# A change to a kernel

A Trainium2 kernel in raw Bass. Each change is traced through the code before it is run; then its result is given, and at the end why.

## The inputs

From the reference program:

~~~python
D_MODEL = 1024
BATCH = 1
SEQ = 512
DEPTH = 2
N_MIXERS = 3
GRID_W = 64
EPS = 1e-6
N_HEADS = 16
HEAD_DIM = D_MODEL // N_HEADS
N_KV_HEADS = 4
Q_BLOCK = 128
ROPE_THETA = 10000.0
HY_ORDER = 2
HY_EMB_DIM = 33
HY_FILTER_WIDTH = 64
HY_FAST_DECAY = 0.3
HY_SLOW_DECAY = 1.5
HY_TARGET = 1e-2
S5_GROUP = 16
S5_GROUPS = D_MODEL // S5_GROUP
S5_STATE = 64
S5_DT_MIN = 1e-3
S5_DT_MAX = 1e-1
D_FF = 2816
DEPTH_2 = 1
HEAD_DIM_2 = 64
N_HEADS_SWA = D_MODEL // (2 * HEAD_DIM_2)
N_KV_SWA = max(1, N_HEADS_SWA // 4)
N_HEADS_FOX = D_MODEL // (2 * HEAD_DIM_2)
WINDOW = 128
BLOCK = 128
D_FF_2 = ((8 * D_MODEL // 3 + 127) // 128) * 128
CONV_WIDTH = 3
NEG = -1e30
Q_A = N_HEADS_SWA * HEAD_DIM_2
KV_A = N_KV_SWA * HEAD_DIM_2
Q_B = N_HEADS_FOX * HEAD_DIM_2
F_B = N_HEADS_FOX
D_IN = Q_A + 2 * KV_A + 3 * Q_B + F_B
D_MIX = Q_A + Q_B
_drawn_inputs = setup_inputs
def setup_inputs(seed=0):
    out = dict(first_inputs(seed))
    for name, value in second_inputs(seed + 1).items():
        if name != "x":
            out[name + "_2"] = value
    return out
def setup_inputs(seed=0):
    import zlib
    import numpy as np
    out = dict(_drawn_inputs(seed))
    spreads = {}
    factors = {'norm1_g': 4.119,
     'norm2_g': 6.176,
     'final_g': 2.676,
     'attn_q_gain': 8.0,
     'attn_k_gain': 8.0,
     'hy_conv_b': 4.703,
     'hy_f_b1': 4.968,
     'hy_f_b2': 3.024,
     'hy_f_freq': 8.0,
     'ffn_conv_b': 8.0,
     'g_attn_2': 6.253,
     'sinks_2': 198.89,
     'g_mlp_2': 3.548,
     'conv_b_2': 8.0}
    for name, (base, spread) in spreads.items():
        noise = np.random.default_rng([zlib.crc32(name.encode()), seed]).standard_normal(out[name].shape)
        drawn = base * np.exp(spread * noise) if base else spread * noise
        out[name] = __import__('jax').numpy.asarray(drawn.astype(out[name].dtype))
    for name, factor in factors.items():
        out[name] = (out[name] * factor).astype(out[name].dtype)
    return out
~~~

## The kernel

This version passes the check below. Parts that the changes do not touch are left out, as marked.

~~~python
import math
import concourse.bass as bass
import numpy as np
from concourse import mybir
from concourse.alu_op_type import AluOpType as ALU
F32 = mybir.dt.float32
F32R = mybir.dt.float32r
ACT = mybir.ActivationFunctionType
AX = mybir.AxisListType
P = 128
L = 512
D = 1024
KT = D // P
LT = L // P
FF = 2816
FT = FF // P
FH = FT // 2
EPS = 1e-6
HD = 64
HEADS = 16
KV_HEADS = 4
SWA_HEADS = 8
# ... lines 23 to 27 left out
GRID_W = 64
# ... lines 29 to 46 left out
COL = {}
_at = 0
for _name, _n in VECTORS:
    COL[_name] = _at
# ... lines 51 to 54 left out
def shape_constants():
# ... lines 56 to 74 left out
    col = (tok % GRID_W).astype(np.float32)[:, None] * inv
# ... lines 76 to 98 left out
def build_program(nc, A, C, out):
# ... lines 100 to 103 left out
    UNIT = 2 * KT * P
# ... lines 105 to 107 left out
    AREA = LO0 + 2 * UNIT * 4
# ... lines 109 to 115 left out
    def region(start, *wanted):
        made = []
        for name, shape, dt in wanted:
            made.append(at(name, start, shape, dt))
            start += (sizeof(shape) + 31) // 32 * 32
# ... lines 121 to 127 stand in the diff
        ("silu_c", [P, 2, KT], F32), ("head_mean", [P, 2], F32), ("swap_m", [P, P], F32),
# ... lines 129 to 135 stand in the diff
    raw = [at(f"w_raw{i}", RAW0 + i * UNIT * 4, [P, UNIT]) for i in range(2)]
    whi = [at(f"w_hi{i}", HI0 + i * UNIT * 4, [P, UNIT], F32R) for i in range(2)]
# ... lines 138 to 140 left out
    bank = [nc.alloc_psum_tensor(f"bank{i}", [P, 512], F32) for i in range(8)]
    spectra = nc.dram_tensor("spectra", (ORDERS, NCH, P, LT, 2, CH), F32).ap()
    sum_f, dif_f = region(X0, ("sum_f", [P, LT, 512], F32), ("dif_f", [P, LT, 512], F32))
# ... lines 144 to 151 left out
    assert HI0 + 29184 + sizeof([P, PT_TILES, P]) <= AREA
    tk_h, tk_l, sum_h, sum_l, dif_h, dif_l = region(
        AREA, ("tk_h", [P, 2, LT, 512], F32R), ("tk_l", [P, 2, LT, 512], F32R),
        ("sum_h", [P, LT, 512], F32R), ("sum_l", [P, LT, 512], F32R),
        ("dif_h", [P, LT, 512], F32R), ("dif_l", [P, LT, 512], F32R))
    assert AREA + 65536 <= ADA0
    arg, turns = region(AREA + 32768, ("sin_arg", [FW, L], F32), ("sin_turns", [FW, L], F32))
    x_rows = at("x_rows", HH0, [P, LT, D])
# ... lines 160 to 165 stand in the diff
    qh, kh, vh, rope, qsq, qf, qt = region(
        AREA, ("q_heads", [HD, HEADS, L], F32), ("k_heads", [HD, KV_HEADS, L], F32),
        ("v_rows", [P, LT, KV_HEADS * HD], F32), ("rope_sb", [P, 2, L], F32),
        ("q_sq", [P, 2, 512], F32), ("q_f", [P, 2, 512], F32), ("q_t", [P, 2, 512], F32))
    rx, = region(AREA + 61440, ("head_factors", [P, 2, 512], F32))
    assert AREA + 65536 <= ADA0
    probs1, = region(AREA + 45056, ("probs1", [P, 2, 512], F32))
    probsT1, = region(AREA + 49152, ("probsT1", [P, 2, LT, 512], F32))
# ... lines 174 to 182 left out
    z_h = at("z_hi", AREA + KT * L * 4, [P, KT, L], F32R)
    z_l = at("z_lo", AREA + 2 * KT * L * 4, [P, KT, L], F32R)
# ... lines 185 to 196 left out
    def sem(name):
        return nc.alloc_semaphore(name)
    def sems(prefix, names):
        return {n: sem(f"{prefix}_{n}") for n in names.split()}
    raw_in = [sem("raw_in0"), sem("raw_in1")]
    raw_done, hi_done, used = sem("raw_done"), sem("hi_done"), sem("units_used")
    ada_in = [sem("ada_in0"), sem("ada_in1")]
    ada_st, ada_mm, ada_ev = sem("ada_steps"), sem("ada_sums"), sem("ada_mods")
    ada_ro, ada_sd, ada_tr = sem("ada_rows_out"), sem("ada_spread"), sem("ada_turned")
# ... lines 206 to 213 stand in the diff
        for dst, src in parts(raw[r % 2]):
            sp.dma_start(dst, src).then_inc(raw_in[r % 2], 16)
# ... lines 216 to 260 left out
    def cols2(w, c0, it_step, it, c1=None):
        src = w.rearrange("(k p) n -> p k n", p=P)
# ... lines 263 to 271 left out
        src = w[half * FH * P:(half + 1) * FH * P, :].rearrange("(k p) n -> p k n", p=P)
# ... lines 273 to 280 left out
    def col(name, i):
        return vec[:, COL[name] + i:COL[name] + i + 1]
# ... lines 283 to 286 left out
    def tile_of(t, i, it, step, sl=slice(None)):
# ... lines 288 to 293 left out
    def ada_load_one(pool, T, c, it):
        if c >= 2:
            pool.wait_ge(ada_st, 9 * T + c + 2 * it)
        elif T:
            pool.wait_ge(ada_st, 9 * T - 1 + c)
        pool.dma_start(ada_raw[c % 2][:], ada_source(T, c, it)).then_inc(ada_in[c % 2], 16)
# ... lines 300 to 302 left out
    def ada_load_rest(pool, T, norm=None):
        if norm:
            norm.pool_zero(pool)
        with pool.Fori(0, KT // 2 - 1) as it:
            for c in range(2):
                ada_load_one(pool, T, 2 + c, it)
                if norm:
                    norm.pool_square(pool, c, it)
# ... lines 311 to 341 left out
    def ada_mods(dve, T):
        dve.wait_ge(ada_tr, T + 1)
        b, h = T // 2, T % 2
        bias = COL["ada_b"] + T * 3 * KT if T < 4 else COL["b_ada_2"] + h * 3 * KT
# ... lines 346 to 353 left out
    for name, n in VECTORS:
# ... lines 355 to 358 left out
        done = 0
# ... lines 360 to 376 left out
        src = C[table][part].rearrange("(t p) k -> p t k", p=P)
# ... lines 378 to 382 left out
        for dst, src in FIRST[:3]:
            sp.dma_start(dst, src).then_inc(prep["small"], 16)
        for dst, src in FILT:
# ... lines 386 to 388 left out
        for dst, src in vec_pieces:
            sp.dma_start(dst, src).then_inc(prep["vecs"], 16)
    def prep_act(act):
        for dst, src in FIRST[3:]:
            act.dma_start(dst, src).then_inc(prep["small"], 16)
        for dst, src in SMALL:
# ... lines 395 to 460 left out
    def filt_mm(pe, n):
# ... lines 462 to 468 left out
        ins.then_inc(fl["fb"], 1)
    def norm_mm(pe, n):
        pe.wait_ge(fl["fa"], n + 1)
        if n >= LT and n % LT == 0:
            pe.wait_ge(fl["nrec"], 2 * (n // LT))
# ... lines 474 to 476 left out
        ins.then_inc(fl["nmm"], 1)
    def norm_row_mm(pe, g):
        pe.wait_ge(fl["nrec"], 2 * g + 2)
        if g:
            pe.wait_ge(fl["nrow"], g)
        for b in range(4):
            ins = nc.tensor.transpose(bank[6][:, b * P:(b + 1) * P], nrm_cols[:, b:b + 1].broadcast_to([P, P]), ident[:])
        ins.then_inc(fl["nbt"], 1)
    def spectra_mm(pe, g, part, k):
        e = 8 * g + 4 * part + k
        if e >= 2:
            pe.wait_ge(fl["ev"], e - 1)
        src = ((sum_h, sum_l), (dif_h, dif_l))[part]
        for t in range(LT):
            if k == 0:
                pe.wait_ge(fl["mlo" if part else "plo"], LT * g + t + 1)
# ... lines 493 to 496 left out
    def filter_pe(pe):
# ... lines 498 to 506 left out
        for g in range(GROUPS):
            for part in range(2):
                for k in range(LT):
# ... lines 510 to 513 left out
                    if nxt is not None and g + 1 < GROUPS:
                        filt_mm(pe, LT * (g + 1) + nxt)
                    for t in {(0, 3): [0], (1, 0): [1], (1, 1): [2], (1, 2): [3]}.get((part, k), []):
# ... lines 517 to 524 stand in the diff
            if n >= 2:
                dve.wait_ge(fl["pm"], n - 1)
                dve.wait_ge(fl["as_"], n - 1)
            dec = decay[:, t, (g % 2) * 512:(g % 2) * 512 + 512]
# ... lines 529 to 537 stand in the diff
            dve.wait_ge(fl["as_"], n + 1)
            if n >= 2:
                dve.wait_ge(fl["nmm"], n - 1)
            nc.vector.tensor_tensor(asum[:, n % 2], afwd[:], abwd[:], ALU.add).then_inc(fl["fa"], 1)
        def lo(n, part):
            dve.wait_ge(fl["mhi" if part else "phi"], n + 1)
            src, h, l_ = ((sum_f, sum_h, sum_l), (dif_f, dif_h, dif_l))[part]
            nc.vector.tensor_tensor(l_[:, n % LT], src[:, n % LT], h[:, n % LT].bitcast(F32), ALU.subtract)\
              .then_inc(fl["mlo" if part else "plo"], 1)
        def rec(g):
            dve.wait_ge(fl["nmm"], LT * (g + 1))
            nc.vector.reciprocal(nrm_cols[:], bank[7][:, 0:4]).then_inc(fl["nrec"], 1)
            dve.wait_ge(fl["nrec"], 2 * g + 1)
            nc.vector.tensor_scalar(nrm_cols[:], nrm_cols[:], 1.0 / L, None, ALU.mult).then_inc(fl["nrec"], 1)
        def ev(g, part, k):
            e = 8 * g + 4 * part + k
            dve.wait_ge(fl["sp"], e + 1)
            dve.wait_ge(fl["nrow"], g + 1)
            if e >= 2:
                dve.wait_ge(fl_st[e % 2], 16 * (e // 2))
            nc.vector.tensor_tensor(spec_out[:, e % 2], bank[4 + e % 2][:], rn_row[:], ALU.mult).then_inc(fl["ev"], 1)
# ... lines 559 to 604 left out
    def filter_act(act):
# ... lines 606 to 623 left out
        for g in range(GROUPS):
            for t in range(LT):
                hi(LT * g + t, 1)
            act.wait_ge(fl["nbt"], g + 1)
            if g:
                act.wait_ge(fl["ev"], 8 * g)
            nc.scalar.activation(rn_row[:], bank[6][:], ACT.Copy).then_inc(fl["nrow"], 1)
# ... lines 631 to 635 left out
    def filter_pool(pool):
        for n in range(GROUPS * LT):
            t = n % LT
            pool.wait_ge(fl["fbused"], n + 1)
            if n >= LT:
                pool.wait_ge(fl["plo"], n - LT + 1)
                pool.wait_ge(fl["mlo"], n - LT + 1)
            nc.gpsimd.tensor_tensor(sum_f[:, t], fwd[:, n % 2], bwd[:, n % 2], ALU.add)
            nc.gpsimd.tensor_tensor(dif_f[:, t], fwd[:, n % 2], bwd[:, n % 2], ALU.subtract).then_inc(fl["pm"], 1)
# ... lines 645 to 647 left out
    def filter_sp(sp):
        for e in range(8 * GROUPS):
            g, part, k = e // 8, e // 4 % 2, e % 4
            o, dh = divmod(g, 2)
            sp.wait_ge(fl["ev"], e + 1)
            sp.dma_start(spectra[o, 2 * dh:2 * dh + 2, :, k, part, :].rearrange("q p c -> p q c"),
                         spec_out[:, e % 2].rearrange("p (q c) -> p q c", q=2)).then_inc(fl_st[e % 2], 16)
    def xload_sp(sp):
        sp.wait_ge(fl["fbused"], GROUPS * LT)
        sp.dma_start(x_rows[:], A["x"][0].rearrange("(t p) d -> p t d", p=P)).then_inc(xs["in"], 16)
    def xload_pe(pe):
        pe.wait_ge(xs["in"], 16)
        for k in range(KT):
            if k >= 4:
                pe.wait_ge(xs["ev"], k - 3)
# ... lines 663 to 665 left out
    def xload_act(act, norm):
        act.wait_ge(fl["plo"], GROUPS * LT)
        act.wait_ge(fl["mlo"], GROUPS * LT)
        for k in range(KT):
            act.wait_ge(xs["pe"], k + 1)
            nc.scalar.activation(x[:, k], bank[k % 4][:], ACT.Copy).then_inc(xs["ev"], 1)
            norm.square(act, k)
            if k == 3:
# ... lines 674 to 679 stand in the diff
    norm_count = {"norms": 0, "modulated": 0}
    class Norm:
        def __init__(self, ready, scale, shift, mods, nxt=None):
            self.s = norm_sems
            self.late = (ring[nxt][0] + 1, ring[nxt][1] + 1, ring[nxt][2]) if nxt else None
            self.ready, self.scale, self.shift, self.mods = ready, scale, shift, mods
            self.a, self.b, self.m = KT * norm_count["norms"], norm_count["norms"], KT * norm_count["modulated"]
            self.ac0, self.pq0 = ADDS * self.b, EARLY * (self.b - 1)
            self.sq0 = EARLY + 2 * self.b
            norm_count["norms"] += 1
            norm_count["modulated"] += shift is not None
            self.done = (norm_sems["lo"], self.a)
        def square(self, act, t):
            act.wait_ge(self.ready[0], self.ready[1] + t + 1)
            if self.b == 0 and t >= 2:
                act.wait_ge(self.s["ac"], t)
            elif t == KT - 1:
                act.wait_ge(self.s["ac"], self.ac0 + ADDS)
            nc.scalar.activation(nsq[:, t % 2], x[:, t], ACT.Square).then_inc(self.s["sq"], 1)
        def act(self, act):
            for t in range(EARLY, KT):
                self.square(act, t)
            self.factors_act(act)
        def factors_act(self, act):
            s = self.s
            act.preload_act_table(ACT.Sqrt)
# ... lines 706 to 711 stand in the diff
            if self.shift is not None:
                for t in range(KT):
                    act.wait_ge(s["t1"], self.m + t + 1)
                    nc.scalar.activation(hh[:, t], nt1[:, t % 2], ACT.Identity, bias=self.shift(t)).then_inc(s["hi"], 1)
        def add_squares(self, eng):
            s = self.s
            nc.vector.memset(nacc[:], 0.0).then_inc(s["ac"], 1)
            for t in range(EARLY):
                eng.wait_ge(s["sq"], t + 1)
                eng.wait_ge(s["ac"], t + 1)
                nc.vector.tensor_tensor(nacc[:], nacc[:], nsq[:, t % 2], ALU.add).then_inc(s["ac"], 1)
        def pool_zero(self, pool):
            pool.wait_ge(self.s["st"], self.b)
            nc.gpsimd.memset(nacc[:], 0.0).then_inc(self.s["ac"], 1)
        def pool_square(self, pool, c, it):
            s = self.s
            pool.wait_ge(self.ready[0], self.ready[1] + c + 1 + 2 * it)
            pool.wait_ge(s["ac"], self.ac0 + c + 1 + 2 * it)
            xt = tile_of(x, c, it, 2)
            nc.gpsimd.tensor_tensor(nsq[:, 1], xt, xt, ALU.mult).then_inc(s["pq"], 1)
            pool.wait_ge(s["pq"], self.pq0 + c + 1 + 2 * it)
            nc.gpsimd.tensor_tensor(nacc[:], nacc[:], nsq[:, 1], ALU.add).then_inc(s["ac"], 1)
        def pool(self, pool):
            pool.wait_ge(self.ready[0], self.ready[1] + 1)
            self.pool_zero(pool)
            for t in range(EARLY):
                self.pool_square(pool, t, 0)
            self.split_late(pool)
        def split_late(self, pool):
            if self.late:
                r, su, n_el = self.late
                pool.wait_ge(hi_done, su + 1)
                pool.wait_ge(raw_done, r)
                nc.gpsimd.tensor_tensor(wlo[su % 2][:, :n_el], raw[r % 2][:, :n_el], whi[su % 2][:, :n_el].bitcast(F32),
                                        ALU.subtract).then_inc(raw_done, 1)
        def pe(self, pe):
            s = self.s
            pe.wait_ge(s["ac"], self.ac0 + ADDS)
            for t, src in enumerate((nacc, nsq[:, 0], nsq[:, 1])):
                if t:
                    pe.wait_ge(s["sq"], self.sq0 + t)
                for b in range(LT):
                    ins = nc.tensor.matmul(bank[7][:, b:b + 1], src[:, b * P:(b + 1) * P], ones[:, 0:1],
                                           start=(t == 0 and b == 0), stop=(t == 2), skip_group_check=True)
            ins.then_inc(s["st"], 1)
            pe.wait_ge(s["rc"], self.b + 1)
            for b in range(LT):
                ins = nc.tensor.transpose(bank[6][:, b * P:(b + 1) * P], rstd_cols[:, 0, b:b + 1].broadcast_to([P, P]), ident[:])
            ins.then_inc(s["bc"], 1)
        def dve(self, dve):
            s = self.s
            dve.wait_ge(s["rt"], self.b + 1)
            nc.vector.reciprocal(rstd_cols[:, 0, 0:LT], rms_cols[:, 0, 0:LT]).then_inc(s["rc"], 1)
# ... lines 765 to 770 stand in the diff
                    if t < KT:
                        nc.vector.scalar_tensor_tensor(x[:, t], x[:, t], self.scale(t), bank[6][:], ALU.mult, ALU.mult)\
                          .then_inc(s["lo"], 1)
                    continue
                if t < KT:
                    if t >= 2:
                        dve.wait_ge(s["lo"], self.a + t - 1)
                    nc.vector.scalar_tensor_tensor(nt1[:, t % 2], x[:, t], self.scale(t), bank[6][:], ALU.mult, ALU.mult)\
                      .then_inc(s["t1"], 1)
                if t >= 1:
                    dve.wait_ge(s["hi"], self.m + t)
                    nc.vector.scalar_tensor_tensor(hl[:, t - 1], nt1[:, (t - 1) % 2], self.shift(t - 1),
# ... lines 783 to 788 stand in the diff
    def gate(b, h, i, it, step):
        c0 = h * 3 * KT + 2 * KT + i
        if isinstance(it, int):
            return mod[:, b, c0 + step * it:c0 + step * it + 1]
        return mod[:, b, bass.ds(c0 + step * it, 1)]
    rp_in, qk = sem("rope_in"), sems("qk", "h0 qf st sw t rt rc rx bc done vd rot")
# ... lines 795 to 807 left out
    def project_pair(pe, s, dsts, ready):
        w = slot_w(s)
        for k in range(KT):
            pe.wait_ge(ready[0], ready[1] + k + 1)
# ... lines 812 to 825 left out
    def qkv_pe(pe, norm):
        def stat(T):
            pe.wait_ge(qk["qf"], T + 1)
            if T >= 1:
                pe.wait_ge(qk["rt"], T)
# ... lines 831 to 833 left out
            ins.then_inc(qk["st"], 1)
# ... lines 835 to 843 left out
rx[:, T % 2, b * P:(b + 1) * P], ident[:])
# ... lines 845 to 871 left out
    def qkv_pool(pool):
        for T in range(NQK):
            pool.wait_ge(qk["rc"], T + 1)
            if T >= 2:
                pool.wait_ge(qk["bc"], T - 1)
            nc.gpsimd.tensor_copy(rx[:, T % 2].rearrange("p (a c) -> p a c", c=HD),
                                  rstd_cols[:, T % 2, :].unsqueeze(2).broadcast_to([P, 2 * LT, HD])).then_inc(qk["rx"], 1)
    def head_dst(T, h):
        return qh[:, 2 * T + h] if T < 8 else kh[:, 2 * (T - 8) + h]
    def qkv_act(act, splits):
        def tile_in(T):
# ... lines 883 to 886 left out
            if T >= 2:
                act.wait_ge(qk["st"], T - 1)
# ... lines 889 to 891 left out
            nc.scalar.activation(qf[:, T % 2], bank[T % 4][:], ACT.Copy, scale=gain_cols[:, g:g + 1]).then_inc(qk["qf"], 1)
        def root(T):
            act.wait_ge(qk["st"], T + 1)
            if T >= 2:
                act.wait_ge(qk["rc"], T - 1)
            nc.scalar.activation(rms_cols[:, T % 2, :], bank[7][:, 0:8], ACT.Sqrt, bias=eps_col[:]).then_inc(qk["rt"], 1)
# ... lines 898 to 905 left out
        nc.scalar.activation(vh[:, 0:2].rearrange("p t n -> p (t n)"), bank[2][:], ACT.Copy)
        nc.scalar.activation(vh[:, 2:4].rearrange("p t n -> p (t n)"), bank[3][:], ACT.Copy).then_inc(qk["vd"], 1)
# ... lines 908 to 919 stand in the diff
                dve.wait_ge(qk["done"], T - 1)
            nc.vector.tensor_tensor(qt[:, T % 2], bank[4 + T % 2][:], rope[:, 1], ALU.mult).then_inc(qk["t"], 1)
            link(nc.vector.tensor_tensor(qf[:, T % 2], qf[:, T % 2], rope[:, 0], ALU.mult))
            dve.wait_ge(qk["t"], T + 1)
            nc.vector.tensor_tensor(qt[:, T % 2], qt[:, T % 2], qf[:, T % 2], ALU.add).then_inc(qk["rot"], 1)
        def rec(T):
            dve.wait_ge(qk["rt"], T + 1)
            if T >= 2:
                dve.wait_ge(qk["rx"], T - 1)
            nc.vector.reciprocal(rstd_cols[:, T % 2, :], rms_cols[:, T % 2, :]).then_inc(qk["rc"], 1)
        def scale(T):
            dve.wait_ge(qk["bc"], T + 1)
            dve.wait_ge(qk["rot"], T + 1)
            nc.vector.tensor_tensor(head_dst(T, 0), qt[0:HD, T % 2], bank[6][0:HD, :], ALU.mult)
            nc.vector.tensor_tensor(head_dst(T, 1), qt[HD:P, T % 2], bank[6][HD:P, :], ALU.mult).then_inc(qk["done"], 1)
        for T in range(NQK):
# ... lines 936 to 939 left out
            if T >= 1:
                scale(T - 1)
        scale(NQK - 1)
        splits(5)
    attend_sems = sems("attend", "sc nm ex pr tr pt o oh ol")
# ... lines 945 to 951 stand in the diff
            self.i0, self.h0, self.j0 = LT * attend_heads[0], attend_heads[0], attend_heads[0] // 2
            attend_heads[0] += heads
# ... lines 954 to 957 left out
        def pe(self, pe, start_waits):
            s, steps = self.s, self.steps
# ... lines 960 to 975 left out
            def values(h):
                pe.wait_ge(s["pt"], self.i0 + LT * (h + 1))
                if h >= 2 and h % 2 == 0:
                    pe.wait_ge(s["ol"], self.j0 + h // 2)
# ... lines 980 to 986 left out
                else:
                    for k in range(LT):
                        c0 = k * P if self.kind == "causal" else 0
                        ins = nc.tensor.matmul(o[:, c0:L], self.v(h, k), pT[:, k, c0:L], start=k == 0, stop=k == LT - 1,
                                               skip_group_check=self.kind == "causal")
# ... lines 992 to 1001 left out
        def act(self, act, extra=None):
            s, steps = self.s, self.steps
            def move(i):
                h, t = steps[i]
                act.wait_ge(s["tr"], self.i0 + i + 1)
                if h >= 2:
                    act.wait_ge(s["o"], self.h0 + h - 1)
                n = self.width(t) // P
                nc.scalar.activation(self.probsT[:, h % 2, 0:n, t * P:(t + 1) * P],
                                     bank[3 + i % 2][:, 0:n * P].rearrange("p (k q) -> p k q", k=n), ACT.Copy).then_inc(s["pt"], 1)
            def heads_out(j):
                act.wait_ge(s["o"], self.h0 + 2 * j + 2)
                nc.scalar.activation(hh[:, self.tile0 + j], bank[5][:], ACT.Copy).then_inc(s["oh"], 1)
            for i, (h, t) in enumerate(steps):
                act.wait_ge(s["nm"], self.i0 + i + 1)
                if i >= 2:
                    act.wait_ge(s["tr"], self.i0 + i - 1)
                w = self.width(t)
                if self.kind == "alibi":
                    nc.scalar.activation(es[:, i % 4:i % 4 + 1], sink_b[:, h:h + 1], ACT.Exp, bias=nmx[:, i % 4:i % 4 + 1])
                    src, sc = biased[:, i % 2, 0:w], 1.0
                else:
                    src, sc = bank[i % 3][:, 0:w], SCALE
                nc.scalar.activation(self.probs[:, i % 2, 0:w], src, ACT.Exp, bias=nmx[:, i % 4:i % 4 + 1], scale=sc,
                                     accum_out=sums[:, i % 4:i % 4 + 1]).then_inc(s["ex"], 1)
                if i >= 1:
                    move(i - 1)
                if i % LT == 2 and i // LT >= 2 and i // LT % 2 == 0:
                    heads_out(i // LT // 2 - 1)
# ... lines 1031 to 1041 stand in the diff
                  .then_inc(s["ol"], 1)
            def maximum(i):
                h, t = steps[i]
# ... lines 1045 to 1047 left out
                if self.kind == "causal":
                    link(nc.vector.tensor_tensor(src[:, w - P:w], src[:, w - P:w], causal[:], ALU.add))
# ... lines 1050 to 1081 left out
    G = HEADS // KV_HEADS
    attn1 = Attend("attn", HEADS, lambda h, t: qh[:, h, t * P:(t + 1) * P], lambda h, t: kh[:, h // G, :],
                   lambda h, k: vh[:, k, (h // G) * HD:(h // G + 1) * HD], lambda t: 0, "plain", 0, probs1, probsT1)
    GA = SWA_HEADS // SWA_KV
    swa = Attend("swa", SWA_HEADS, lambda h, t: qa[:, h, t * P:(t + 1) * P],
                 lambda h, t: ka[:, h // GA, max(t - 1, 0) * P:(t + 1) * P],
# ... lines 1088 to 1096 stand in the diff
            for i in range(4):
                load(sp, self.r0 + i, 0, cols2(self.w, 2 * P * i, 0, 0))
        def pe(self, pe):
            for i in range(4):
                pe.wait_ge(raw_done, self.r0 + i + 1)
# ... lines 1102 to 1108 stand in the diff
                                pe.wait_ge(sm, v)
                        ks = slice(h * P, (h + 1) * P)
                        ins = three_pass(bank[(2 * i + h) % 4][:], (w[0][:, k, ks], w[1][:, k, ks]),
                                         (self.src[0][:, k], self.src[1][:, k]), k == 0, k == KT - 1)
                    ins.then_inc(used if h else self.s["t0"], 1)
        def dve(self, dve, split):
# ... lines 1115 to 1121 stand in the diff
                    nc.vector.scalar_tensor_tensor(x[:, m], bank[m % 4][:], gate(self.b, 0, m, 0, 0), x[:, m],
                                                   ALU.mult, ALU.add).then_inc(self.s["x"], 1)
        def act(self, act, split):
            for i in range(4):
                split(i)
    class Ffn:
        def __init__(self, b, w_up, w_down, norm, conv_w, conv_b, gate_off, both, nxt, T):
            self.s = sems(f"ffn{b}", "t0 a1 cv cg sl hd hi hl dn xd")
            self.b, self.w_up, self.w_down, self.norm = b, w_up, w_down, norm
            self.conv_w, self.conv_b, self.gate_off, self.both = conv_w, conv_b, gate_off, both
            self.nxt, self.T = nxt, T
            self.up = [ring[f"up{b}_{h}"] for h in (0, 1)]
            self.dn = [ring[f"dn{b}_{h}"] for h in (0, 1)]
            self.val_off = FF - gate_off
# ... lines 1136 to 1144 left out
        def pe(self, pe):
            s = self.s
            for half in (0, 1):
                r0, s0 = self.up[half][0:2]
                def up(c, it, half=half, r0=r0, s0=s0, gated=False):
# ... lines 1150 to 1154 left out
                    if gated:
                        first, second = project_pair(pe, s0 + c, banks, self.norm.done)
                        first.then_inc(s["t0"], 1)
                        second.then_inc(used, 1)
                    else:
                        project(s0 + c, 0, banks[0]).then_inc(s["t0"], 1)
# ... lines 1161 to 1189 left out
        def act(self, act):
            s = self.s
            for half in (0, 1):
                r0, s0, n_el, n = self.up[half]
                def up(c, it, half=half, s0=s0):
                    U = FH * half + c
                    p = U % 2
                    act.wait_ge(s["t0"], U + 1 + 2 * it)
                    g = self.cols(half, c, it, "g")
                    mid = g[2] if self.both else g[1]
                    nc.scalar.activation(fc[:, p], bank[2 * p][:], ACT.Identity, bias=g[3], scale=mid).then_inc(s["a1"], 1)
                    act.wait_ge(used, s0 + c + 1 + 2 * it)
                    if self.both:
                        v = self.cols(half, c, it, "v")
                        nc.scalar.activation(fv[:, p], bank[2 * p + 1][:], ACT.Identity, bias=v[3], scale=v[2]).then_inc(s["a1"], 1)
                    act.wait_ge(s["cg"], U + 1 + 2 * it)
                    nc.scalar.activation(fs[:, p], fc[:, p], ACT.Silu).then_inc(s["sl"], 1)
                    act.wait_ge(s["hd"], U + 1 + 2 * it)
                    nc.scalar.activation(tile_of(hid_h, c, it, 2), fh[:, p], ACT.Copy).then_inc(s["hi"], 1)
                act.preload_act_table(ACT.Silu)
                split_ahead(act, split_hi, n, r0, s0, n_el, self.dn[half][0:3], up)
                nxt = self.up[1][0:3] if half == 0 else self.nxt
                r0, s0, n_el, n = self.dn[half]
                split_ahead(act, split_hi, n, r0, s0, n_el, nxt, lambda c, it: None, 2 - half)
# ... lines 1214 to 1274 left out
    hs = sems("hyena", "t0 m d1 d2 zh zl f px yf yh yl iv ze zu zh2 zl2 tr")
# ... lines 1276 to 1289 left out
        def unit(c, it, gated=False):
# ... lines 1291 to 1306 left out
    def u_tile(c, it, h, sl=slice(None)):
        return tile_of(u, 2 * c + h, it, 4, sl)
    def hyena_in_act(act):
        act.preload_act_table(ACT.Identity)
        def unit(c, it):
            act.wait_ge(hs["t0"], c + 1 + 2 * it)
            for h in range(2):
                if h:
                    act.wait_ge(used, in_s + c + 1 + 2 * it)
                nc.scalar.activation(u_tile(c, it, h), bank[2 * (c % 2) + h][:], ACT.Identity,
                                     bias=dcol("hy_conv_b", 2 * c + h, it, 4),
                                     scale=dcol("hy_conv_w", 3 * KT + 2 * c + h, it, 4)).then_inc(hs["m"], 1)
        split_ahead(act, split_hi, IN_UNITS, in_r, in_s, in_n, None, unit)
    def hyena_in_dve(dve):
        def unit(c, it):
# ... lines 1322 to 1326 left out
            for h in range(2):
                dve.wait_ge(hs["d1"], 2 * c + h + 1 + 4 * it)
                t0 = u_tile(c, it, h, slice(0, L - 1))
# ... lines 1330 to 1432 left out
                    nc.vector.tensor_tensor(z_l[:, ct], z, z_h[:, ct].bitcast(F32), ALU.subtract).then_inc(hs["zl2"], 1)
# ... lines 1434 to 1487 left out
        for i, src in enumerate((f_8, f_m8)):
# ... lines 1489 to 1565 left out
    def hybrid_act(act, splits):
        act.wait_ge(hy["wf"], 16)
        nc.scalar.activation(wf_h[:], wf[:], ACT.Copy).then_inc(hy["wfh"], 1)
        for T in range(18):
# ... lines 1570 to 1581 left out
            if T == 10:
# ... lines 1583 to 1585 left out
                nc.scalar.activation(f_l[:], f_l[:], ACT.Ln, bias=1.0).then_inc(hy["fa"], 1)
    def hybrid_dve(dve, splits):
        n = [0]
        def link(ins):
            n[0] += 1
            ins.then_inc(hy["ch"], 1)
            dve.wait_ge(hy["ch"], n[0])
        dve.wait_ge(hy["wfh"], 1)
        nc.vector.tensor_tensor(wf_l[:], wf[:], wf_h[:].bitcast(F32), ALU.subtract).then_inc(hy["wfh"], 1)
        for T in range(18):
# ... lines 1596 to 1609 left out
            if T == 12:
                dve.wait_ge(hy["fa"], 2)
                link(nc.vector.scalar_tensor_tensor(f_x[:], f_x[:], 0.0, f_l[:], ALU.min, ALU.subtract))
                nc.vector.memset(f_one[:], 1.0).then_inc(hy["ch"], 1)
                n[0] += 1
                dve.wait_ge(hy["ch"], n[0])
                link(nc.vector.tensor_tensor_scan(f_n[:], f_one[:], f_x[:], 0.0, ALU.mult, ALU.add))
                nc.vector.tensor_scalar(f_8[:], f_n[:], 1.0 / SCALE, None, ALU.mult)
                nc.vector.tensor_scalar(f_m8[:], f_n[:], -1.0 / SCALE, None, ALU.mult).then_inc(hy["fb"], 1)
    fo = sems("out", "pe ev")
    fo_dma = sem("out_stored")
    def out_pe(pe, norm):
        pe.wait_ge(norm.done[0], norm.done[1] + KT)
        for i in range(2 * LT):
            t, half = divmod(i, 2)
            if i >= 4:
                pe.wait_ge(fo["ev"], i - 3)
# ... lines 1627 to 1629 left out
    def out_act(act):
        for i in range(2 * LT):
            t, half = divmod(i, 2)
            act.wait_ge(fo["pe"], i + 1)
            nc.scalar.activation(out_rows[:, t, half * 512:half * 512 + 512], bank[i % 4][:], ACT.Copy).then_inc(fo["ev"], 1)
    def out_sp(sp):
        for t in range(LT):
# ... lines 1637 to 1655 stand in the diff
        r0, s0, n_el, n = ring[key]
        def go(i):
# ... lines 1658 to 1663 left out
    with nc.Block() as block:
# ... lines 1665 to 1685 left out
        def _(pool):
# ... lines 1687 to 1698 left out
            ada_load_rest(pool, 3, n3)
            n3.split_late(pool)
            ada_spread(pool, 3)
            n4.pool(pool)
            pool.wait_ge(used, out_s + 4)
            ada_load_first(pool, 4)
# ... lines 1705 to 1712 stand in the diff
            n8.pool(pool)
        @block.scalar
        def _(act):
# ... lines 1716 to 1719 left out
            n1.factors_act(act)
            qkv_act(act, ahead(split_hi, act, "qkv", "wo"))
            attn1.act(act)
            back1.act(act, ahead(split_hi, act, "wo", "up0_0"))
            n2.act(act)
            ffn0.act(act)
            n3.act(act)
            hyena_in_act(act)
            hyena_act(act)
# ... lines 1729 to 1735 stand in the diff
            fox.act(act)
            back3.act(act, ahead(split_hi, act, "wout", "up2_0"))
            n7.act(act)
# ... lines 1739 to 1742 left out
        def _(dve):
# ... lines 1744 to 1755 left out
            back1.dve(dve, ahead(split_lo, dve, "wo", "up0_0"))
            ada_mods(dve, 1)
            n2.dve(dve)
# ... lines 1759 to 1761 left out
            ada_evict(dve, 3)
            hyena_in_dve(dve)
# ... lines 1764 to 1777 stand in the diff
            n8.dve(dve)
        @block.tensor
        def _(pe):
# ... lines 1781 to 1789 left out
            back1.pe(pe)
            ada_turn(pe, 1)
            n2.pe(pe)
            ffn0.pe(pe)
            n3.pe(pe)
            hyena_in_pe(pe, n3)
            hyena_pe(pe)
# ... lines 1797 to 1803 stand in the diff
            swa.pe(pe, [(hy["ea"], 18), (hy["ed"], len(HEAD_TILES)), (hy["aux"], 32)])
            fox.pe(pe, [(hy["aux"], 32), (swa.s["ol"], swa.j0 + SWA_HEADS // 2)])
            back3.pe(pe)
            n7.pe(pe)
# ... lines 1808 to 1810 left out
USED_INPUTS = ["x", "c", "ada_w", "ada_b", "norm1_g", "norm2_g", "final_g", "attn_w_qkv", "attn_w_o", "attn_q_gain",
# ... lines 1812 to 1815 left out
def kernel(**inputs):
# ... lines 1817 to 1819 left out
    arrays, A, C = {}, {}, {}
    for name in USED_INPUTS:
        a = np.ascontiguousarray(inputs[name])
        arrays[f"in_{name}"] = a
        A[name] = nc.dram_tensor(f"in_{name}", a.shape, mybir.dt.from_np(a.dtype), kind="ExternalInput").ap()
    for name, a in shape_constants().items():
        a = np.ascontiguousarray(a)
        arrays[f"table_{name}"] = a
        C[name] = nc.dram_tensor(f"table_{name}", a.shape, mybir.dt.from_np(a.dtype), kind="ExternalInput").ap()
# ... lines 1829 to 1832 left out
~~~

## The check

Each version is built for the chip and then run in the instruction-level simulator with its race detector on. The run must end, and the outputs must be finite and agree with the reference within bounds. A version can fail by a data race, a semaphore race, a deadlock, NaN or inf, wrong values, a read of memory that it has not written, or a refusal by the build. The simulator fills memory that was never written with NaN and refuses most reads of bytes that still belong to an earlier tile. The race detector takes semaphore waits and drains, with what follows from them, as order. Queue order serves between TensorE's matmuls and transposes, except in the row-tile case below; on another engine it does not order a compute instruction's write after an earlier compute instruction's read, whatever the distance. It also counts as data races, when nothing orders them, two engines on one PSUM bank and 32-partition quadrant, reads included; two matmuls from different row tiles of one tiling mode into one bank and quadrant; and two Pool instructions in which different Q7 cores both read or both write the same 16 partitions, the cores being counted from each operand's start partition. A wait on an engine's compute instruction covers its earlier compute instructions. Most reads of SBUF or PSUM bytes last written under another tensor's name are refused, padding included.

## Change 1, to the kernel above

~~~diff
--- before.py
+++ after.py
@@ -121,7 +121,7 @@
             assert start <= TOP, name
         return made
     (ident, ones, eps_col, vec, mod, gsc, silu_c, head_mean, swap_m, gain_cols, fcols, rms_cols, rstd_cols,
-     mxs, nmx, sums, recs, es, bf_col, sink_b, nrm_cols) = region(
+     mxs, nmx, sums, recs, es, bf_col, sink_b, nrm_cols, fg2, fgs) = region(
         CONST0,
         ("ident", [P, P], F32), ("ones", [P, 32], F32), ("eps_col", [P, 1], F32),
         ("vec", [P, VECTOR_ROWS], F32), ("mod", [P, 3, 6 * KT], F32), ("gsc", [P, 3, 2, KT], F32),
@@ -129,7 +129,7 @@
         ("gain_cols", [P, 2], F32), ("fcols", [FW, 3], F32), ("rms_cols", [P, 2, 8], F32),
         ("rstd_cols", [P, 2, 8], F32), ("mxs", [P, 4], F32), ("nmx", [P, 4], F32), ("sums", [P, 4], F32),
         ("recs", [P, 4], F32), ("es", [P, 4], F32), ("bf_col", [FOX_HEADS, 1], F32),
-        ("sink_b", [P, SWA_HEADS], F32), ("nrm_cols", [P, 4], F32))
+        ("sink_b", [P, SWA_HEADS], F32), ("nrm_cols", [P, 4], F32), ("fg2", [P, KT, 2], F32), ("fgs", [P, KT], F32))
     x = at("x_res", X0, [P, KT, L])
     hh = at("h_hi", HH0, [P, KT, L], F32R)
     hl = at("h_lo", HL0, [P, KT, L], F32R)
@@ -160,6 +160,7 @@
     NORM0 = AREA + 57344
     nsq, nt1, nacc = region(NORM0, ("norm_sq", [P, 2, 512], F32), ("norm_t", [P, 2, 512], F32),
                             ("norm_sum", [P, 512], F32))
+    wacc, = region(AREA + 45056, ("norm_wsum", [P, 512], F32))
     ada_row, = region(NORM0 + 4096, ("ada_row", [3 * 32, 2, 512], F32))
     ada_rows, = region(NORM0 + 10240, ("ada_rows", [3 * KT, P], F32))
     assert NORM0 + 10752 <= ADA0
@@ -206,8 +207,13 @@
     ada_sd0 = sem("ada_spread_first")
     prep = sems("prep", "small vecs consts x trans cols silu")
     sn = sems("sin", "pe chain act")
-    fl = sems("filt", "in fb fbused fa as_ pm nmm nrec nbt nrow phi plo mhi mlo sp ev st")
+    fl = sems("filt", "in fb fbused fa as_ pm nmm nrec nbt nrow phi plo mhi mlo sp ev")
     xs = sems("xload", "in pe ev")
+    own_step, own_steps = sem("vector_own_step"), [0]
+    def chained(dve, ins):
+        own_steps[0] += 1
+        ins.then_inc(own_step, 1)
+        dve.wait_ge(own_step, own_steps[0])
     def load(sp, r, it, parts):
         if r >= 2:
             sp.wait_ge(raw_done, r - 1 + 2 * it)
@@ -517,8 +523,6 @@
                         if g + 1 < GROUPS:
                             norm_mm(pe, LT * (g + 1) + t)
     def filter_dve(dve):
-        chain = [0]
-        step = sem("filt_zero_row")
         def fb(n):
             g, t = divmod(n, LT)
             dve.wait_ge(fl["fb"], n + 1)
@@ -529,9 +533,7 @@
             nc.vector.tensor_tensor(fwd[:, n % 2], bank[2 * (n % 2)][:], dec, ALU.mult)
             ins = nc.vector.tensor_tensor(bwd[:, n % 2], bank[2 * (n % 2) + 1][:], dec, ALU.mult)
             if t == 0:
-                ins.then_inc(step, 1)
-                chain[0] += 1
-                dve.wait_ge(step, chain[0])
+                chained(dve, ins)
                 ins = nc.vector.memset(bwd[0:1, n % 2, :], 0.0)
             ins.then_inc(fl["fbused"], 1)
         def asum_(n):
@@ -674,6 +676,7 @@
                 for i in range(2):
                     act.wait_ge(fl_st[i], 16 * 4 * GROUPS)
                 split_hi(act, qkv_r, qkv_s, 0, UNIT)
+    dn = sems("double", "g w c rt bc x")
     norm_sems = sems("norm", "sq pq ac st rt rc bc t1 hi lo")
     EARLY = KT - 2
     ADDS = EARLY + 1
@@ -706,6 +709,9 @@
             act.wait_ge(s["st"], self.b + 1)
             nc.scalar.activation(rms_cols[:, 0, 0:LT], bank[7][:, 0:LT], ACT.Sqrt, bias=eps_col[:], scale=1.0 / D)\
               .then_inc(s["rt"], 1)
+            self.split_and_shift(act)
+        def split_and_shift(self, act):
+            s = self.s
             if self.late:
                 r, su, n_el = self.late
                 split_hi(act, r, su, 0, n_el)
@@ -765,6 +771,9 @@
             if self.mods is not None:
                 dve.wait_ge(ada_ev, self.mods)
             dve.wait_ge(s["bc"], self.b + 1)
+            self.modulate(dve)
+        def modulate(self, dve):
+            s = self.s
             dve.wait_ge(self.ready[0], self.ready[1] + KT)
             for t in range(KT + 1):
                 if self.shift is None:
@@ -783,6 +792,71 @@
                                                    hh[:, t - 1].bitcast(F32), ALU.add, ALU.subtract).then_inc(s["lo"], 1)
             if self.late:
                 dve.wait_ge(raw_done, self.late[0] + 1)
+    class DoubleNorm(Norm):
+        def gain2(self, dve):
+            g = vec[:, COL["final_g"]:COL["final_g"] + KT]
+            nc.vector.tensor_tensor(fg2[:, :, 1], g, g, ALU.mult)
+            nc.vector.memset(fg2[:, :, 0], 1.0).then_inc(dn["g"], 1)
+        def pool_square(self, pool, c, it):
+            pool.wait_ge(dn["w"], c + 1)
+            super().pool_square(pool, c, it)
+            nc.gpsimd.scalar_tensor_tensor(wacc[:], nsq[:, 1], fg2[:, c, 1:2], wacc[:], ALU.mult, ALU.add)\
+              .then_inc(dn["w"], 1)
+        def factors_act(self, act):
+            s = self.s
+            act.preload_act_table(ACT.Sqrt)
+            act.wait_ge(s["st"], self.b + 1)
+            nc.scalar.activation(rms_cols[:, 0, 0:LT], bank[7][:, 0:2 * LT:2], ACT.Sqrt, bias=eps_col[:], scale=1.0 / D)\
+              .then_inc(s["rt"], 1)
+            act.wait_ge(dn["c"], 3)
+            nc.scalar.activation(rms_cols[:, 1, 0:LT], rstd_cols[:, 1, 0:LT], ACT.Sqrt, bias=eps_col[:], scale=1.0 / D)\
+              .then_inc(dn["rt"], 1)
+            self.split_and_shift(act)
+        def pe(self, pe):
+            s = self.s
+            pe.wait_ge(s["ac"], self.ac0 + ADDS)
+            pe.wait_ge(dn["w"], EARLY + 1)
+            for b in range(LT):
+                for i, src in enumerate((nacc, wacc)):
+                    nc.tensor.matmul(bank[7][:, 2 * b + i:2 * b + i + 1], src[:, b * P:(b + 1) * P], ones[:, 0:1],
+                                     start=(b == 0 and i == 0), stop=False, skip_group_check=True)
+            for t in range(2):
+                pe.wait_ge(s["sq"], self.sq0 + t + 1)
+                for b in range(LT):
+                    ins = nc.tensor.matmul(bank[7][:, 2 * b:2 * b + 2], nsq[:, t, b * P:(b + 1) * P], fg2[:, EARLY + t, :],
+                                           start=False, stop=t == 1, skip_group_check=True)
+            ins.then_inc(s["st"], 1)
+            pe.wait_ge(s["rc"], self.b + 1)
+            for b in range(LT):
+                ins = nc.tensor.transpose(bank[6][:, b * P:(b + 1) * P], rstd_cols[:, 0, LT + b:LT + b + 1].broadcast_to([P, P]), ident[:])
+            ins.then_inc(s["bc"], 1)
+            for b in range(LT):
+                ins = nc.tensor.transpose(bank[5][:, b * P:(b + 1) * P], rstd_cols[:, 0, b:b + 1].broadcast_to([P, P]), ident[:])
+            ins.then_inc(dn["bc"], 1)
+        def dve(self, dve):
+            s = self.s
+            n = [0]
+            def link(ins):
+                n[0] += 1
+                ins.then_inc(dn["c"], 1)
+                dve.wait_ge(dn["c"], n[0])
+            r1, m2 = rstd_cols[:, 0, 0:LT], rstd_cols[:, 1, 0:LT]
+            dve.wait_ge(s["rt"], self.b + 1)
+            link(nc.vector.reciprocal(r1, rms_cols[:, 0, 0:LT]))
+            link(nc.vector.tensor_tensor(m2, bank[7][:, 1:2 * LT:2], r1, ALU.mult))
+            link(nc.vector.tensor_tensor(m2, m2, r1, ALU.mult))
+            dve.wait_ge(dn["rt"], 1)
+            link(nc.vector.reciprocal(rstd_cols[:, 1, LT:2 * LT], rms_cols[:, 1, 0:LT]))
+            nc.vector.tensor_tensor(rstd_cols[:, 0, LT:2 * LT], rstd_cols[:, 1, LT:2 * LT], r1, ALU.mult).then_inc(s["rc"], 1)
+            dve.wait_ge(ada_ev, self.mods)
+            link(nc.vector.tensor_tensor(fgs[:], vec[:, COL["final_g"]:COL["final_g"] + KT], gsc[:, 2, 0, :], ALU.mult))
+            dve.wait_ge(s["bc"], self.b + 1)
+            self.modulate(dve)
+        def residual(self, dve):
+            dve.wait_ge(dn["bc"], 1)
+            for t in range(KT):
+                nc.vector.scalar_tensor_tensor(x[:, t], x[:, t], col("final_g", t), bank[5][:], ALU.mult, ALU.mult)\
+                  .then_inc(dn["x"], 1)
     def mod_norm(ready, b, h, nxt=None):
         return Norm(ready, lambda t: gsc[:, b, h, t:t + 1],
                     lambda t: mod[:, b, h * 3 * KT + t:h * 3 * KT + t + 1], 2 * (2 * b + h) + 2, nxt)
@@ -908,12 +982,8 @@
         splits(5)
     def qkv_dve(dve, splits):
         dve.wait_ge(rp_in, 16)
-        n = [0]
-        ch = sem("rot_chain")
         def link(ins):
-            n[0] += 1
-            ins.then_inc(ch, 1)
-            dve.wait_ge(ch, n[0])
+            chained(dve, ins)
         def rotate(T):
             dve.wait_ge(qk["sw"], T + 1)
             if T >= 2:
@@ -945,7 +1015,7 @@
     attend_heads = [0]
     class Attend:
         def __init__(self, name, heads, q, k, v, first, kind, tile0, probs, probsT):
-            self.s = dict(attend_sems, ch=sem(f"{name}_chain"))
+            self.s = attend_sems
             self.heads, self.q, self.k, self.v, self.first, self.kind = heads, q, k, v, first, kind
             self.tile0, self.probs, self.probsT = tile0, probs, probsT
             self.steps = [(h, t) for h in range(heads) for t in range(LT)]
@@ -1031,11 +1101,9 @@
             move(len(steps) - 1)
             heads_out(self.heads // 2 - 1)
         def dve(self, dve, extra=None):
-            s, steps, n = self.s, self.steps, [0]
+            s, steps = self.s, self.steps
             def link(ins):
-                n[0] += 1
-                ins.then_inc(s["ch"], 1)
-                dve.wait_ge(s["ch"], n[0])
+                chained(dve, ins)
             def heads_out(j):
                 dve.wait_ge(s["oh"], self.j0 + j + 1)
                 nc.vector.tensor_tensor(hl[:, self.tile0 + j], bank[5][:], hh[:, self.tile0 + j].bitcast(F32), ALU.subtract)\
@@ -1088,9 +1156,12 @@
                  lambda h, k: va[:, k, (h // GA) * HD:(h // GA + 1) * HD], lambda t: max(t - 1, 0), "alibi", 0, probs2, probsT2)
     fox = Attend("fox", FOX_HEADS, lambda h, t: qfx[:, h, t * P:(t + 1) * P], lambda h, t: kfx[:, h, 0:(t + 1) * P],
                  lambda h, k: vfx[:, k, h * HD:(h + 1) * HD], lambda t: 0, "causal", SWA_HEADS // 2, probs2, probsT2)
+    back_sems = sems("back", "t0 x")
+    backs = [0]
     class Back:
-        def __init__(self, name, key, w, b, src, ready):
-            self.s = sems(name, "t0 x")
+        def __init__(self, key, w, b, src, ready):
+            self.s, self.t, self.x0 = back_sems, 4 * backs[0], KT * backs[0]
+            backs[0] += 1
             self.r0, self.s0 = ring[key][0:2]
             self.w, self.b, self.src, self.ready = w, b, src, ready
         def sp(self, sp):
@@ -1102,7 +1173,7 @@
                 w = slot_w(self.s0 + i)
                 for h in range(2):
                     if i >= 2:
-                        pe.wait_ge(self.s["x"], 2 * i + h - 3)
+                        pe.wait_ge(self.s["x"], self.x0 + 2 * i + h - 3)
                     for k in range(KT):
                         if i == 0 and h == 0:
                             for sm, v in self.ready(k):
@@ -1115,7 +1186,7 @@
             for i in range(4):
                 for h in range(2):
                     m = 2 * i + h
-                    dve.wait_ge(self.s["t0"], i + 1)
+                    dve.wait_ge(self.s["t0"], self.t + i + 1)
                     if h:
                         dve.wait_ge(used, self.s0 + i + 1)
                         split(i)
@@ -1637,19 +1708,18 @@
             sp.wait_ge(fo["ev"], 2 * t + 2)
             sp.dma_start(out[0, t * P:(t + 1) * P, :], out_rows[:, t]).then_inc(fo_dma, 16)
         sp.wait_ge(fo_dma, 16 * LT)
-    back1 = Back("wo", "wo", A["attn_w_o"][0], 0, (hh, hl), lambda k: [(attn1.s["ol"], attn1.j0 + k + 1)])
-    back2 = Back("hyout", "hyout", A["hy_w_out"][0], 1, (z_h, z_l), lambda k: [(hs["zl2"], k + 1)])
-    back3 = Back("wout", "wout", A["w_out_2"], 2, (hh, hl),
+    back1 = Back("wo", A["attn_w_o"][0], 0, (hh, hl), lambda k: [(attn1.s["ol"], attn1.j0 + k + 1)])
+    back2 = Back("hyout", A["hy_w_out"][0], 1, (z_h, z_l), lambda k: [(hs["zl2"], k + 1)])
+    back3 = Back("wout", A["w_out_2"], 2, (hh, hl),
                  lambda k: [(swa.s["ol"], swa.j0 + k + 1)] if k < 4 else [(fox.s["ol"], fox.j0 + k - 3)])
     n1 = mod_norm((xs["ev"], 0), 0, 0, "qkv")
-    n2 = mod_norm((back1.s["x"], 0), 0, 1, "up0_0")
+    n2 = mod_norm((back1.s["x"], back1.x0), 0, 1, "up0_0")
     ffn0 = Ffn(0, A["ffn_w_up"][0], A["ffn_w_down"][0], n2, "ffn_conv_w", "ffn_conv_b", 0, False, ring["hyin"][0:3], 2)
     n3 = mod_norm((ffn0.s["xd"], KT), 1, 0, "hyin")
-    n4 = mod_norm((back2.s["x"], 0), 1, 1, "up1_0")
+    n4 = mod_norm((back2.s["x"], back2.x0), 1, 1, "up1_0")
     ffn1 = Ffn(1, A["ffn_w_up"][1], A["ffn_w_down"][1], n4, "ffn_conv_w", "ffn_conv_b", 0, False, ring["win"][0:3], 4)
-    n5 = Norm((ffn1.s["xd"], KT), lambda t: col("final_g", t), None, None)
-    n6 = mod_norm(n5.done, 2, 0, "win")
-    n7 = mod_norm((back3.s["x"], 0), 2, 1, "up2_0")
+    n6 = DoubleNorm((ffn1.s["xd"], KT), lambda t: fgs[:, t:t + 1], lambda t: mod[:, 2, t:t + 1], 2 * 4 + 2, "win")
+    n7 = mod_norm((back3.s["x"], back3.x0), 2, 1, "up2_0")
     ffn2 = Ffn(2, A["w_up_2"], A["w_down_2"], n7, "conv_w_2", "conv_b_2", FF, True, None, None)
     n8 = Norm((ffn2.s["xd"], KT), lambda t: col("g_final_2", t), None, None)
     def ahead(split, eng, key, nxt):
@@ -1705,8 +1775,14 @@
             ada_load_rest(pool, 4)
             ada_spread(pool, 4)
             ada_load_first(pool, 5)
-            ada_load_rest(pool, 5, n5)
-            n6.pool(pool)
+            pool.wait_ge(ffn1.s["hl"], 2 * FH)
+            pool.wait_ge(dn["g"], 1)
+            nc.gpsimd.memset(wacc[:], 0.0).then_inc(dn["w"], 1)
+            n6.pool_zero(pool)
+            for c in range(EARLY):
+                ada_load_one(pool, 5, 2 + c, 0)
+                n6.pool_square(pool, c, 0)
+            n6.split_late(pool)
             ada_spread(pool, 5)
             hybrid_pool(pool)
             n7.pool(pool)
@@ -1729,7 +1805,6 @@
             back2.act(act, ahead(split_hi, act, "hyout", "up1_0"))
             n4.act(act)
             ffn1.act(act)
-            n5.act(act)
             n6.act(act)
             hybrid_act(act, ahead(split_hi, act, "win", "wout"))
             swa.act(act)
@@ -1764,14 +1839,16 @@
             hyena_dve(dve)
             back2.dve(dve, ahead(split_lo, dve, "hyout", "up1_0"))
             n4.dve(dve)
+            n6.gain2(dve)
             ffn1.dve(dve)
-            n5.dve(dve)
             n6.dve(dve)
+            n6.residual(dve)
             ada_step(dve, 5, KT - 1, 0)
             ada_evict(dve, 5)
             hybrid_dve(dve, ahead(split_lo, dve, "win", "wout"))
             swa.dve(dve)
             fox.dve(dve)
+            dve.wait_ge(dn["x"], KT)
             back3.dve(dve, ahead(split_lo, dve, "wout", "up2_0"))
             n7.dve(dve)
             ffn2.dve(dve)
@@ -1797,7 +1874,6 @@
             back2.pe(pe)
             n4.pe(pe)
             ffn1.pe(pe)
-            n5.pe(pe)
             n6.pe(pe)
             hybrid_pe(pe, n6)
             pe.wait_ge(hy["in"], 32)
~~~

### Trace

1. Hunks in order.
- `fg2` [P,8,2] and `fgs` [P,8] join the constants (96 bytes per partition).
- `wacc` [P,512] is placed at AREA+45056.
- `fl["st"]` goes. `chained`, on `vector_own_step`, replaces the filter, rotate and attend chains.
- New `dn` semaphores: g w c rt bc x.
- `Norm` is split into `split_and_shift` and `modulate`. New `DoubleNorm` uses banks 5, 6, 7, both rows of `rstd_cols`/`rms_cols`, and `nsq`, `nacc`, `wacc`.
- `Back` shares `back_sems`, with bases `t`, `x0`.
- n5 is removed and n6 takes its place. Pool runs six unrolled load-and-square trips, and DVE gains `gain2`, `residual` and a wait on `dn["x"]`.

2. Shared chain. `chained` raises `own_step` by one and waits for the running total. All users printed are DVE code, so increments and waits alternate on one engine in program order. Values are met only by their own increment. Closed.

3. Back. Bases are 0/4/8 for `t0` and 0/8/16 for `x`. The PE waits `x0+2*i+h-3`: for back2, i=2, h=0 this is 9, the first `x` of back2. The DVE waits `self.t + i + 1`, so 5 for the first unit. n2, n4 and n7 take the matching `x0`. `used` stays global. Closed.

4. Norm counts after removing n5. n6 now has b=4, so `a`=32, `ac0`=28, `pq0`=18, `sq0`=14. Earlier norms give ac 4×7=28, pq 3×6=18 (n2 to n4) and lo 4×8=32. For sq, n1 gives 8 and n2 to n4 give 2 each, 14 in all. The removed norm had no shift, so `m`=32 holds. The counts agree.

5. Pool loads. `ada_load_one(pool, 5, 2 + c, 0)` for c=0..5 waits `ada_st` at 45+2..45+7, the same values as the old loop's 45+c+2*it. The added wait `ffn1.s["hl"], 22` needs both up halves of ffn1. `ada_load_first` comes before it. The DVE steps for T=5 inside the Ffn are left out, so a cycle cannot be checked there; the printed values show none.

6. `gain2`. The multiply and the memset write disjoint elements of `fg2`; `dn["g"]` on the second covers the first. Pool waits `dn["g"], 1` before any read. The PE reads `fg2` after `dn["w"]` and `ac`, both of which follow Pool's wait. `gain2` is issued before `ffn1.dve`, so it does not depend on Pool's wait for `hl`.

7. Pool squares, c=0. `dn["w"]` is 1 from the `wacc` memset; `ac` is 29 from `pool_zero`. The product goes to `nsq[:, 1]` (pq 19), the sum to `nacc` (ac 30), then the weighted add reads `nsq[:, 1]` and raises `dn["w"]` to 2. At c=1, `dn["w"], 2` holds back the overwrite of `nsq[:, 1]` until that read ends. A middle trip, c=3, waits w=4 and ac=32. Pool against itself is ordered.

8. Last trip, c=5: product (pq 24), the `nacc` add (ac 28+7=35), then the `wacc` operation reads `nsq[:, 1]` and raises `dn["w"]` to 7. Who writes `nsq[:, 1]` next? Act does: the inherited `act` runs `square` for t=6 and t=7, and t=7 writes `nsq[:, t % 2]`, that is `nsq[:, 1]`.
Its waits are `self.ready` at 8+8=16 and, since t == KT-1, `ac` at `ac0 + ADDS` = 35. The value 35 comes from the `nacc` add, issued before the `wacc` operation. A wait on an engine's compute instruction covers its earlier compute instructions, not the later reader.

9. Could another edge close step 8? `DoubleNorm` overrides `pool_square`, `factors_act`, `pe` and `dve`, but neither `square` nor `act`. `dn["w"], EARLY + 1` is waited on only by the PE, before its `wacc` matmuls; Act meets the PE's `st` only after the square of t=7. `ready` is ffn1's `xd`. Pool's later instructions, `split_late` and `ada_spread(pool, 5)`, follow the read; the former waits for Act's split, which comes after the square. T=5 loads precede the c=5 square, so an `xd` that depended on them would still not pass the `wacc` read. The Trainium skill's architecture overview says engines run in parallel and synchronise only by semaphores. Act's write of `nsq[:, 1]` is therefore unordered with Pool's c=5 read. This is a write-after-read race on SBUF.

10. PE. On bank 7 only b=0, i=0 has start. By the Trainium skill's PSUM page that clears the bits of the bank for the written quadrants; later first writes overwrite and the two-column `nsq` products then accumulate into columns 2b, 2b+1. Each column's first write precedes its accumulation. Act reads even columns; DVE reads odd ones after `rt`, so the two reads of bank 7 are ordered.

11. DVE factors. Links give c=1, 2, 3; Act waits c=3, its root raises `dn["rt"]`, DVE takes the reciprocal (c=4), the product raises `rc`. With r1 = 1/rms and m2 = weighted mean × r1², the second factor is that of the second norm. `fgs` (c=5) is waited on before `modulate`. No cycle.

12. `residual` writes x in place after `modulate` read it. `modulate` waits `hi` through 40, which follows every `t1`, so those reads are covered. Bank 5 is ordered by `dn["bc"]`. Bank 5 use in `hybrid_pe` and the tensors under AREA+45056 in ffn1 are left out; no verdict rests on them.

13. Forecast. The Pool weighted add being a legal Pool instruction is not settled by the printed lines, a smaller risk of a build refusal. The race of step 8 holds on every schedule for a detector that goes by waits: of Pool's signals Act needs only ac 35, while the last reader of `nsq[:, 1]` signals `dn["w"]` 7. A data race is expected first.

Verdict before the run: it fails with a data race (chance of passing: 6 in 100).

### Result

The version was refused by the build.

~~~text
ValueError: I-1328: Engine Pool is invalid for TensorScalarPtr instruction. Must be DVE. A scalar_tensor_tensor runs only on the Vector engine (DVE), and the compiler refuses the program. Use nc.vector.scalar_tensor_tensor
  line 1906, in kernel: build_program(nc, A, C, out)
  line 1755, in build_program: @block.gpsimd
  line 1784, in _: n6.pool_square(pool, c, 0)
  line 803, in pool_square: nc.gpsimd.scalar_tensor_tensor(wacc[:], nsq[:, 1], fg2[:, c, 1:2], wacc[:], ALU.mult, ALU.add)\
~~~

## Trying a fix

Build error I-1328 says Pool cannot run TensorScalarPtr, which is what change 1's `nc.gpsimd.scalar_tensor_tensor` on `wacc` becomes; the call is reached at c=0. Step 13 left this open. Pool keeps the job with two `tensor_tensor` calls: scale `nsq[:, 1]` in place by a broadcast gain column, then add it to `wacc`. Scaling must wait for the `nacc` add, `ac` at `ac0 + c + 2`; the add must wait for the product. Each trip then raises `dn["w"]` twice: 2c+1 before it, 2c+3 after, 13 at the end. The build also hid step 8's race: Act's square of t=7 overwrites `nsq[:, 1]` on `ac` 35 alone of Pool's signals, so it needs `dn["w"]` 13 too. The only other printed Pool arithmetic is `tensor_tensor`.

~~~diff
--- before.py
+++ after.py
@@ -799,8 +799,14 @@
             nc.vector.memset(fg2[:, :, 0], 1.0).then_inc(dn["g"], 1)
         def pool_square(self, pool, c, it):
-            pool.wait_ge(dn["w"], c + 1)
+            pool.wait_ge(dn["w"], 2 * c + 1)
             super().pool_square(pool, c, it)
-            nc.gpsimd.scalar_tensor_tensor(wacc[:], nsq[:, 1], fg2[:, c, 1:2], wacc[:], ALU.mult, ALU.add)\
-              .then_inc(dn["w"], 1)
+            pool.wait_ge(self.s["ac"], self.ac0 + c + 2)
+            nc.gpsimd.tensor_tensor(nsq[:, 1], nsq[:, 1], fg2[:, c, 1:2].broadcast_to([P, 512]), ALU.mult).then_inc(dn["w"], 1)
+            pool.wait_ge(dn["w"], 2 * c + 2)
+            nc.gpsimd.tensor_tensor(wacc[:], wacc[:], nsq[:, 1], ALU.add).then_inc(dn["w"], 1)
+        def square(self, act, t):
+            if t == KT - 1:
+                act.wait_ge(dn["w"], 2 * EARLY + 1)
+            super().square(act, t)
         def factors_act(self, act):
             s = self.s
@@ -816,5 +822,5 @@
             s = self.s
             pe.wait_ge(s["ac"], self.ac0 + ADDS)
-            pe.wait_ge(dn["w"], EARLY + 1)
+            pe.wait_ge(dn["w"], 2 * EARLY + 1)
             for b in range(LT):
                 for i, src in enumerate((nacc, wacc)):
~~~

Pool's arithmetic is now only `tensor_tensor`, with the stride-zero column form that printed code uses for other operands. Every reuse of `nsq[:, 1]` follows a wait, and both Act and the PE wait for 13, which Pool reaches without needing Act's square of t=7. The remaining risk lies in left-out lines: bank 5 in `hybrid_pe` against `residual`, the bytes under `wacc`, and ffn1's T=5 steps against Pool's `hl` wait. Passing is somewhat more likely than not. Chance of passing: 62 in 100.

The patched version passed the check.

The run confirms that the build takes both Pool `tensor_tensor` calls, broadcast column included, and that the check finds no race, deadlock or wrong value; the patched version was not run on a chip. The patch cures the refusal for the check and keeps the double norm. It gives up the single Pool instruction, and Act's last square now also waits for the `wacc` work. The `square` override was not tested alone. The left-out lines named as risks raised no failure.

## Why change 1 failed

The rule that decides the case comes from the message: a `scalar_tensor_tensor` runs only on the Vector engine. Shapes, values and waits play no part. Before the change Pool's squares used only `tensor_tensor`, and the `nacc` add was Pool's last reader of `nsq[:, 1]`, so Act's wait on `ac` covered it. The separate ordering gap lay in a program that was refused; no run shows it.

On a chip. The build refuses this version, so no program exists and nothing reaches a chip.

The trace in hindsight. Step 7 walked through "then the weighted add reads `nsq[:, 1]` and raises `dn["w"]` to 2" and assumed that Pool accepts the instruction. Step 13 left its legality as "a smaller risk" and ranked a race above it, although a refusal at build comes before any race can be detected. The printed code hinted at it: the other printed `scalar_tensor_tensor` calls are all `nc.vector`, while the `nc.gpsimd` compute lines shown are memset, tensor_copy and tensor_tensor. That pattern does not prove the rule, which the message states.

Step 8's gap is real by the code: of Pool's signals Act waited only for `ac`, from an add issued before the last read. The patched version does not have it, because its `square` waits on `dn["w"]`.

Step 11 calls `m2` the weighted mean times r1²; bank 7 holds the weighted sum, and the mean comes only from `scale=1.0 / D` in Act's second root. The step's conclusion about the second factor still holds.

To carry over. A `scalar_tensor_tensor` on `nc.gpsimd` is refused by the build, whatever its operands and waits; issue it on `nc.vector` or write it as operations that Pool takes. For any operation new to an engine, settle first whether the engine takes it, since a build refusal comes before any race. When a new last reader of a shared buffer signals a new semaphore, check that the next writer is ordered after that reader, by a wait on the new semaphore or by another chain of waits; a wait on the older reader's signal alone does not cover it.
